# A change to a kernel

A Trainium2 kernel in raw Bass. Each change is traced through the code before it is run; then its result is given, and at the end why.

## The inputs

From the reference program:

~~~python
D_MODEL = 1024
BATCH = 1
SEQ = 256
DEPTH = 2
CHUNK = 64
N_EVEN = (DEPTH + 1) // 2
N_ODD = DEPTH // 2
EPS = 1e-6
NEG_INF = -1e30
HEAD_DIM = 64
A_HEADS = 8
A_KV_HEADS = 2
A_GROUP = A_HEADS // A_KV_HEADS
A_WINDOW = 128
A_WIN_CHUNKS = A_WINDOW // CHUNK
B_HEADS = 8
B_LEFT_CHUNKS = 8
B_MAX_REL = 256
A_Q_W = A_HEADS * HEAD_DIM
A_KV_W = A_KV_HEADS * HEAD_DIM
B_W = B_HEADS * HEAD_DIM
IN_W = A_Q_W + 2 * A_KV_W + 3 * B_W
IN_SPLITS = [A_Q_W, A_Q_W + A_KV_W, A_Q_W + 2 * A_KV_W, A_Q_W + 2 * A_KV_W + B_W, A_Q_W + 2 * A_KV_W + 2 * B_W]
MIX_W = A_Q_W + B_W
C_HEADS = 16
C_Q_LORA = 384
C_KV_LORA = 256
C_NOPE = 64
C_ROPE = 32
C_QK = C_NOPE + C_ROPE
C_V = 64
ROPE_THETA = 10000.0
Q_BLOCK = 128
D_FF = 2816
N_EXPERTS = 8
TOP_K = 2
EXPERT_FF = 3584
kernel_name = "hybrid_chunk_causal_swa_u2_mla_moe"
~~~

The reference program's inputs, by name, type and shape:

~~~text
x: float32 [1, 256, 1024]
ev_attn_norm: float32 [1, 1024]
ev_w_in: float32 [1, 1024, 2304]
ev_a_q_norm: float32 [1, 64]
ev_a_k_norm: float32 [1, 64]
ev_a_sinks: float32 [1, 8]
ev_b_q_norm: float32 [1, 64]
ev_b_k_norm: float32 [1, 64]
ev_b_rel_bias: float32 [1, 8, 513]
ev_w_out: float32 [1, 1024, 1024]
ev_ffn_norm: float32 [1, 1024]
ev_w_gate: float32 [1, 1024, 2816]
ev_w_up: float32 [1, 1024, 2816]
ev_w_down: float32 [1, 2816, 1024]
od_attn_norm: float32 [1, 1024]
od_w_dq: float32 [1, 1024, 384]
od_q_a_norm: float32 [1, 384]
od_w_uq: float32 [1, 384, 1536]
od_w_dkv: float32 [1, 1024, 288]
od_kv_a_norm: float32 [1, 256]
od_w_ukv: float32 [1, 256, 2048]
od_q_norm: float32 [1, 96]
od_k_norm: float32 [1, 96]
od_w_o: float32 [1, 1024, 1024]
od_ffn_norm: float32 [1, 1024]
od_router: float32 [1, 1024, 8]
od_e_gate: float32 [1, 8, 1024, 3584]
od_e_up: float32 [1, 8, 1024, 3584]
od_e_down: float32 [1, 8, 3584, 1024]
~~~

## The kernel

This version passes the check below. Parts that the changes do not touch are left out, as marked.

~~~python
from contextlib import ExitStack
import numpy as np
import concourse.bass as bass
from concourse import mybir
ALU = mybir.AluOpType
ACT = mybir.ActivationFunctionType
AX = mybir.AxisListType
F32 = mybir.dt.float32
F32R = mybir.dt.float32r
I32 = mybir.dt.int32
P = 128
D = 1024
KD = D // P
SEQ = 256
TB = SEQ // P
# ... lines 16 to 19 left out
A_HEADS, A_KV, B_HEADS = 8, 2, 8
IN_W = 2304
MAX_REL = 256
C_HEADS, C_NOPE, C_ROPE, C_V = 16, 64, 32, 64
C_QK = C_NOPE + C_ROPE
Q_LORA, KV_LORA = 384, 256
D_FF = 2816
N_EXP = 8
E_FF = 3584
CAP = 128
OVER = 3
SLOTS = N_EXP + OVER
NW = 512
RING = 7
PIECE = KD * NW
SPLITS = 4
QUARTER = PIECE // 4
LEAD = SPLITS
# ... lines 38 to 42 left out
C_ID, C_TRI, C_IOTA, C_DIST, C_MASK, C_ROT = 0, 128, 256, 384, 768, 1152
C_ALL = C_ROT + TB * 2 * C_ROPE
# ... lines 45 to 49 left out
    for b, at, keys in ((0, 0, P), (1, P, 2 * P)):
# ... lines 51 to 63 left out
def plan(w, last):
    pieces, quarters = [], []
    def add(stage, src, nk, n, place, kind="", c=0):
# ... lines 67 to 72 left out
    def cols(ap, c0, n):
# ... lines 74 to 94 left out
        for j, (stage, src, nk, n) in enumerate(small):
# ... lines 96 to 106 left out
def trunk(nc, a, out, last=4):
    x_in, const = a["x"], a["const"]
# ... lines 109 to 121 left out
    with ExitStack() as ctx:
        def sb(name, shape, dt=F32):
            return ctx.enter_context(nc.sbuf_tensor(name, shape, dt))
        def sem(name):
            return ctx.enter_context(nc.semaphore(name))
# ... lines 127 to 129 left out
        xres = sb("xres", [P, TB, D])
        h = sb("h", [P, TB, D])
        hT_hi = sb("hT_hi", [P, KD, SEQ], F32R)
        hT_lo = sb("hT_lo", [P, KD, SEQ], F32R)
        aT_hi = sb("aT_hi", [P, 5, SEQ], F32R)
        aT_lo = sb("aT_lo", [P, 5, SEQ], F32R)
# ... lines 136 to 138 left out
        cst = sb("cst", [P, C_ALL])
# ... lines 140 to 142 left out
        gq = sb("gq", [P, C_QK])
        gk = sb("gk", [P, C_QK])
        sinks = sb("sinks", [P, A_HEADS])
        eps = sb("eps", [P, 1])
        ss = sb("ss", [P, 68])
        rt = sb("rt", [P, 68])
        rinv = sb("rinv", [P, 68])
        nmax = sb("nmax", [P, 2, 4])
        mx = sb("mx", [P, 2, 2])
# ... lines 152 to 154 left out
        ident = cst[:, C_ID:C_ID + P]
        g_fwd = {0: 0, 1: 8, 2: 16, 3: 35}
        NORM = 66
# ... lines 158 to 165 left out
        acf = act_t[:, :, :].rearrange("p t n -> p (t n)")
# ... lines 167 to 170 left out
        kr_t = acf[:, 0:2 * C_ROPE].rearrange("p (m n) -> p m n", m=4)
        bias0 = scratch[:, 4608:4608 + B_HEADS * P].rearrange("p (h n) -> p h n", h=B_HEADS)
        bias1 = scratch[:, 5632:5632 + 2 * B_HEADS * P].rearrange("p (h n) -> p h n", h=B_HEADS)
        lat = y[:, 0:TB * Q_LORA].rearrange("p (t n) -> p t n", t=TB)
        lkv = gsf[:, 0:TB * (KV_LORA + C_ROPE)].rearrange("p (t n) -> p t n", t=TB)
        bank = [ctx.enter_context(nc.psum_tensor(f"bank{i}", [P, NW], F32)) for i in range(8)]
        arrived = [sem(f"arrived{i}") for i in range(RING)]
        hi_ready = sem("hi_ready")
        lo_ready = sem("lo_ready")
# ... lines 180 to 185 stand in the diff
        ones_set = sem("ones_set")
        gains_turned = sem("gains_turned")
# ... lines 188 to 192 left out
        h_ready = sem("h_ready")
# ... lines 194 to 208 left out
        braw_loaded = sem("braw_loaded")
# ... lines 210 to 264 left out
        def o_psum(g):
            r = 64 * (g % 2)
            return bank[6 + g % 2][r:r + 64, 0:SEQ]
        if last >= 4:
            route = sb("route", [P, 16, TB * N_EXP])
            pos_t = sb("pos_t", [P, TB, SLOTS + 1])
            gate_t = sb("gate_t", [P, TB, SLOTS])
            cnt = sb("cnt", [P, 4, N_EXP])
            ids_f = sb("ids_f", [P, 4])
            ids = sb("ids", [1, 4], I32)
            cur = sb("cur", [P, 3, TB])
# ... lines 276 to 282 stand in the diff
            gain_row_loaded = sem("gain_row_loaded")
            cur_ready = sem("cur_ready")
# ... lines 285 to 301 left out
            e_added = sem("e_added")
            e_once = sem("e_once")
        NORM_OF = {"in": 0, "dq": 2, "dkv": 2}
        X_ADDS = {0: 0, 1: 4, 2: 8, 3: 12}
# ... lines 306 to 313 stand in the diff
                   .then_inc(gains_loaded, 16)
            sp.dma_start(g_rows[G_QA:G_QA + 3, :], a["od_q_a_norm"][0].rearrange("(k p) -> k p", p=P))\
               .then_inc(gains_loaded, 16)
            sp.dma_start(g_rows[G_KVA:G_KVA + 2, :], a["od_kv_a_norm"][0].rearrange("(k p) -> k p", p=P))\
               .then_inc(gains_loaded, 16)
            for row, name in ((G_AQ, "ev_a_q_norm"), (G_AK, "ev_a_k_norm"), (G_BQ, "ev_b_q_norm"),
                              (G_BK, "ev_b_k_norm")):
                sp.dma_start(g_rows[row:row + 1, 0:HD], a[name]).then_inc(gains_loaded, 16)
            for row, name in ((G_CQ, "od_q_norm"), (G_CK, "od_k_norm")):
                sp.dma_start(g_rows[row:row + 1, 0:C_NOPE], a[name][:, 0:C_NOPE]).then_inc(gains_loaded, 16)
            for n, p in enumerate(pieces):
                before = [m for m in range(n) if pieces[m]["place"] == p["place"]]
                if before:
                    sp.wait_ge(lo_ready, pieces[before[-1]]["q1"])
                if p["stage"] == "ffn" and p["place"] >= 5 and all(pieces[m]["stage"] != "ffn" for m in before):
# ... lines 329 to 334 stand in the diff
                        src = a["od_e_down"][0, bass.ds(e, 1), c * NW:(c + 1) * NW, :].rearrange(
                            "o (k p) n -> p (o k) n", p=P)
                    else:
                        src = a["od_e_" + kind][0, bass.ds(e, 1), :, c * NW:(c + 1) * NW].rearrange(
                            "o (k p) n -> p (o k) n", p=P)
                    dst = ring[:, i % RING, :].rearrange("p (k n) -> p k n", k=src.shape[1])
                    sp.dma_start(dst, src).then_inc(arrived[i % RING], 16)
                for i, (kind, c) in enumerate(order):
                    if i < RING:
                        before = [m for m in range(len(pieces)) if pieces[m]["place"] == i]
                        sp.wait_ge(lo_ready, pieces[before[-1]]["q1"])
                        if i == 5:
                            sp.wait_ge(pv_done, HEADS)
                    else:
                        sp.wait_ge(lo_ready, NQ + 4 * (i - RING + 1))
                    load(0, i, kind, c)
                with sp.Fori(1, N_EXP) as e:
                    for i, (kind, c) in enumerate(order):
                        sp.wait_ge(lo_ready, e * EQ + (NQ + 4 * (i - RING + 1)))
# ... lines 354 to 359 stand in the diff
                        for i, (kind, c) in enumerate(order):
                            sp.wait_ge(lo_ready, o * EQ + (N_EXP * EQ + NQ + 4 * (i - RING + 1)))
                            load(e, i, kind, c)
                slots = over + N_EXP
                sp.wait_ge(lo_ready, slots * EQ + (NQ + 4 * (1 - RING)))
                load(0, 0, *order[0])
                sp.wait_ge(e_added, slots * 4 + 4)
            else:
                sp.wait_ge(x_added, 4 * last)
            sp.dma_start(out[0].rearrange("(t p) d -> p t d", p=P), xres[:, :, :]).then_inc(stored, 16)
            sp.wait_ge(stored, 16)
# ... lines 371 to 382 stand in the diff
            tri = cst[:, C_TRI:C_TRI + P]
            pe.matmul(bank[5][:, 0:8], tri, mask(0), start=True, stop=True)
# ... lines 385 to 388 left out
            pe.wait_ge(route_ready, 1)
            over = pe.value_load(ids[0:1, 3:4], min_val=0, max_val=OVER)
            slots = over + N_EXP
            pe.wait_ge(slot_ready, 1)
            def gather():
                for k in range(KD):
                    for t in range(TB):
                        mm = pe.matmul(bank[2 + k // 4][:, (k % 4) * P:(k % 4 + 1) * P],
                                       h[:, t, k * P:(k + 1) * P], oh[:, t, 0:CAP],
                                       start=(t == 0), stop=(t == 1))
                    if k % 4 == 3:
                        mm.then_inc(gathered, 1)
            def quarter(s, q):
# ... lines 402 to 405 left out
                for m in range(2):
                    at = m * NW
                    wh, wl = w_hi[:, place, at:at + NW], w_lo[:, place, at:at + NW]
                    if kind == "down":
                        half = slice(c % 2 * CAP, (c % 2 + 1) * CAP)
                        mm = three(bank[4 + m][:, :], aT_hi[:, j, half], aT_lo[:, j, half], wh, wl,
                                   c == 0 and j == 0, c == NCH - 1 and j == 3)
                    else:
                        k = 2 * j + m
                        b = 2 * (c % 2) + (kind == "up")
                        mm = three(bank[b][:, :], hT_hi[:, k, 0:CAP], hT_lo[:, k, 0:CAP], wh, wl,
                                   k == 0, k == KD - 1)
                mm.then_inc(quarter_used, 1)
            pe.wait_ge(h_ready, 1)
# ... lines 420 to 422 left out
            with pe.Fori(0, slots) as s:
                def turn(c):
                    pe.wait_ge(e_hidden, s * NCH + (c + 1))
                    for b in range(4):
                        mm = pe.transpose(bank[6 + c % 2][:, b * P:(b + 1) * P],
                                          y[:, (c % 2) * NW + b * P:(c % 2) * NW + (b + 1) * P], ident)
                    mm.then_inc(e_turned, 1)
                for i, (kind, c) in enumerate(order):
                    if kind != "down" and c == 1:
                        pe.wait_ge(e_added, s * 4 + (1 + (kind == "up")))
# ... lines 433 to 439 left out
                    if kind == "gate" and c == 0:
                        pe.wait_ge(slot_ready, s + 2)
                        pe.wait_ge(e_added, s * 4 + 4)
                        for t in range(TB):
                            mm = pe.transpose(bank[7][:, t * P:(t + 1) * P], oh[:, t, CAP:2 * CAP], ident)
                        mm.then_inc(weight_turned, 1)
# ... lines 446 to 455 left out
                for t in range(TB):
                    for half in range(2):
                        pe.matmul(bank[2 + 4 * t + half][:, :], wT[:, t, :],
                                  y[:, half * NW:(half + 1) * NW], start=True, stop=True).then_inc(combined, 1)
        @block.tensor
        def _(pe):
            def three(dst, hi, lo, whi, wlo, first, final):
                pe.matmul(dst, hi, whi, start=first, stop=False)
                pe.matmul(dst, lo, whi, start=False, stop=False)
                return pe.matmul(dst, hi, wlo, start=False, stop=final)
            def product(q, dst, s_hi, s_lo):
# ... lines 467 to 469 left out
                for k in range(k0, k0 + kn):
                    for t in range(TB):
                        for o in range(0, p["n"], NW):
                            m = min(NW, p["n"] - o)
                            at = (k - k0) * p["n"] + o
                            mm = three(dst(t, o // NW)[:, 0:m], s_hi(k, t), s_lo(k, t),
                                       w_hi[:, q % SPLITS, at:at + m], w_lo[:, q % SPLITS, at:at + m],
                                       *flags(p, k))
                mm.then_inc(quarter_used, 1)
                return mm
# ... lines 480 to 484 left out
            def sT(buf):
                return lambda k, t: buf[:, k, t * P:(t + 1) * P]
# ... lines 487 to 493 stand in the diff
                        for t in range(TB):
                            k = 2 * b + kk
                            at = kk * SEQ + t * P
                            mm = pe.transpose(bank[b][:, at:at + P], xres[:, t, k * P:(k + 1) * P], ident)
                    mm.then_inc(hT_turned, 1)
# ... lines 499 to 507 left out
            def attention(g0, g1):
                for i in range(g0, g1 + 4):
                    if i < g1:
# ... lines 511 to 515 left out
                        for j, src in enumerate((qs(0), qs(1), ks(0), ks(1))):
                            mm = pe.transpose(bank[i % 2][0:w, j * P:(j + 1) * P], src, ident)
                        mm.then_inc(qk_turned, 1)
# ... lines 519 to 530 left out
                    if g0 <= j < g1:
                        pe.wait_ge(p_ready, j + 1)
                        for m in range(3):
                            mm = pe.transpose(bank[4 + j % 2][:, m * P:(m + 1) * P],
                                              pn[:, j % 2, m * P:(m + 1) * P], ident)
                        mm.then_inc(p_turned, 1)
# ... lines 537 to 546 left out
            def ffn():
                chunks = max(pieces[n]["c"] for n in stage_pieces("ffn")) + 1
                width = [min(NW, D_FF - c * NW) for c in range(chunks)]
                def turn(c):
                    pe.wait_ge(hidden_ready, c + 1)
                    for b in range(width[c] // P):
                        for t in range(TB):
                            at = (b % 2) * SEQ + t * P
                            mm = pe.transpose(bank[2 * (c % 2) + b // 2][:, at:at + P],
                                              act_t[:, t, b * P:(b + 1) * P], ident)
                    mm.then_inc(hidden_turned, 1)
# ... lines 558 to 576 left out
            pe.wait_ge(consts_loaded, 16)
            pe.wait_ge(gains_loaded, 16 * 12)
            pe.transpose(bank[7][:, 0:43], g_rows[:, :], ident[0:43, 0:43]).then_inc(gains_turned, 1)
            turn_norm(0)
            pe.wait_ge(hT_lo_ready, KD)
# ... lines 582 to 586 left out
            if last >= 2:
                turn_norm(1)
                pe.wait_ge(hT_lo_ready, 2 * KD)
                ffn()
            if last >= 3:
                turn_norm(2)
                pe.wait_ge(hT_lo_ready, 3 * KD)
# ... lines 594 to 596 left out
                for k in range(5):
                    for t in range(TB):
                        src = lat[:, t, k * P:(k + 1) * P] if k < 3 else lkv[:, t, (k - 3) * P:(k - 2) * P]
                        mm = pe.transpose(bank[k // 2][:, (k % 2) * SEQ + t * P:(k % 2) * SEQ + (t + 1) * P],
                                          src, ident)
                mm.then_inc(lat_turned, 1)
                pe.wait_ge(lat_lo, 5)
                projection("uq", sT(aT_hi), sT(aT_lo))
                projection("ukv", lambda k, t: aT_hi[:, 3 + k, t * P:(t + 1) * P],
                           lambda k, t: aT_lo[:, 3 + k, t * P:(t + 1) * P])
# ... lines 607 to 610 left out
                projection("o", sT(hT_hi), sT(hT_lo))
            if last >= 4:
                experts_pe(pe, three, turn_norm)
        def experts_act(act, norm):
            act.wait_ge(gain_row_loaded, 32)
# ... lines 616 to 621 stand in the diff
            over = act.value_load(ids[0:1, 3:4], min_val=0, max_val=OVER)
            slots = over + N_EXP
            def take_gathered(first):
                for m in range(2):
                    act.wait_ge(gathered, first + m)
                    act.activation(hT_hi[:, 4 * m:4 * m + 4, 0:CAP],
# ... lines 628 to 630 left out
            for q in range(LEAD - 1):
# ... lines 632 to 636 left out
            with act.Fori(0, slots) as s:
# ... lines 638 to 649 left out
                for i, (kind, c) in enumerate(order):
                    for j in range(4):
                        if kind == "down" and c == NCH - 2 and j == 3:
                            turned(NCH - 1)
                        split(4 * i + j + LEAD - 1)
                    if kind == "gate":
                        act.wait_ge(quarter_used, s * EQ + (NQ + 4 * (i + 1)))
                        act.activation(gsf[:, (c % 2) * NW:(c % 2 + 1) * NW], bank[2 * (c % 2)][:, :], ACT.Silu)\
# ... lines 658 to 660 left out
                    if kind == "gate" and c:
                        turned(c - 1)
                act.wait_ge(quarter_used, s * EQ + (NQ + EQ))
# ... lines 664 to 676 stand in the diff
                ins.then_inc(act_step, 1)
                act.wait_ge(act_step, step[0])
            split = [0]
            def split_to(q1):
                while split[0] < min(q1, NQ):
                    q = split[0]
                    n, k0, kn = quarters[q]
                    p = pieces[n]
                    if k0 == 0:
                        act.wait_ge(arrived[p["place"]], 16 * (p["turn"] + 1))
                    if q >= SPLITS:
                        act.wait_ge(quarter_used, q - SPLITS + 1)
                    m = kn * p["n"]
                    at = k0 * p["n"]
# ... lines 691 to 696 stand in the diff
                for k in range(KD):
                    if k % 2 == 0:
                        act.wait_ge(hT_turned, 4 * n + k // 2 + 1)
# ... lines 700 to 706 stand in the diff
                for t in range(TB):
                    sq = act.activation(h[:, t, :], xres[:, t, :], ACT.Square, accum_out=ss[:, NORM + t:NORM + t + 1])
                link(sq)
                act.activation(rt[:, NORM:NORM + TB], ss[:, NORM:NORM + TB], ACT.Sqrt, bias=eps[:, 0:1],
                               scale=1.0 / D).then_inc(norm_sqrt, 1)
            def projection(stage, then=None):
                for i, c in stage_lin(stage):
                    p = pieces[c["piece"]]
                    for q in range(p["q0"], p["q1"]):
                        split_to(q + LEAD)
# ... lines 717 to 726 left out
            def attention(g0, g1):
                act.wait_ge(rows_loaded, 48)
                for i in range(g0, g1 + 4):
# ... lines 730 to 756 left out
                    if g0 <= j < g1:
                        act.wait_ge(pv_done, j + 1)
                        act.activation(o_place(hT_hi, j), o_psum(j), ACT.Copy).then_inc(o_hi, 1)
# ... lines 760 to 810 left out
            if last >= 3:
# ... lines 812 to 834 left out
                for dst, src in ((hf[:, 0:16 * C_QK], qc[:, 0, :]), (gsf[:, 0:10 * C_QK], qc[:, 1, 0:10 * C_QK]),
                                 (y[:, 0:6 * C_QK], qc[:, 1, 10 * C_QK:])):
                    act.activation(dst, src, ACT.Square).then_inc(squared, 1)
# ... lines 838 to 856 left out
        def rope(eng, t, buf, link):
            half = C_ROPE // 2
# ... lines 859 to 864 left out
            tmp = buf.rearrange("p (m h n) -> p m h n", m=4, h=C_HEADS)
            for m, (u, w) in enumerate(((q1, cos), (q2, sin), (q2, cos), (q1, sin))):
                o = eng.tensor_tensor(tmp[:, m], u, w, ALU.mult)
            link(o)
            eng.tensor_tensor(q1, tmp[:, 0], tmp[:, 1], ALU.subtract)
            return eng.tensor_tensor(q2, tmp[:, 2], tmp[:, 3], ALU.add)
        def experts_dve(dve, norm, link):
            R = lambda i: route[:, i, :].rearrange("p (t e) -> p t e", e=N_EXP)
            dve.wait_ge(gain_row_loaded, 32)
# ... lines 874 to 883 stand in the diff
            wide = lambda v: v.unsqueeze(2).to_broadcast([P, TB, N_EXP])
            for n, (src, hot, top) in enumerate(((1, 2, 10), (3, 4, 11))):
                m = route[:, top, 0:TB]
                first = route[:, top, TB:2 * TB]
                link(dve.tensor_reduce(m, R(src), AX.X, ALU.max))
                link(dve.tensor_tensor(R(5), R(src), wide(m), ALU.is_equal))
                link(dve.tensor_tensor(R(5), R(5), R(14), ALU.mult))
                link(dve.tensor_reduce(first, R(5), AX.X, ALU.min))
                link(dve.tensor_tensor(R(hot), R(14), wide(first), ALU.is_equal))
                if n == 0:
                    link(dve.scalar_tensor_tensor(R(3), R(2), -3e38, R(1), ALU.mult, ALU.add))
# ... lines 895 to 904 stand in the diff
            link(dve.reciprocal(w1, w1))
            link(dve.tensor_tensor(w2, route[:, 13, 0:TB], w1, ALU.mult))
            dve.tensor_tensor(R(6), R(2), wide(w1), ALU.mult)
            link(dve.tensor_tensor(R(7), R(4), wide(w2), ALU.mult))
            link(dve.tensor_tensor(R(6), R(6), R(7), ALU.add))
            dve.wait_ge(counted, 1)
            link(dve.tensor_tensor(R(8), bank[5][:, 0:TB * N_EXP].rearrange("p (t e) -> p t e", e=N_EXP), R(0),
                                   ALU.mult))
            link(dve.tensor_tensor(R(8), R(8), R(0), ALU.add))
# ... lines 914 to 939 stand in the diff
            iota = cst[:, C_IOTA:C_IOTA + CAP]
            for t in range(TB):
                o = dve.tensor_scalar(oh[:, t, 0:CAP], iota, pos_t[:, t, 0:1], None, ALU.is_equal)
            o.then_inc(slot_ready, 1)
            def take_gathered(first):
                for m in range(2):
                    dve.wait_ge(e_hi, first + m)
                    dve.tensor_tensor(hT_lo[:, 4 * m:4 * m + 4, 0:CAP],
                                      bank[2 + m][:, :].rearrange("p (a n) -> p a n", a=4),
                                      hT_hi[:, 4 * m:4 * m + 4, 0:CAP].bitcast(F32), ALU.subtract).then_inc(e_lo, 1)
            take_gathered(1)
            for q in range(LEAD - 1):
                dve.wait_ge(hi_ready, NQ + q + 1)
                place = (NQ + q) % SPLITS
                dve.tensor_tensor(w_lo[:, place, :], ring[:, 0, q * QUARTER:(q + 1) * QUARTER],
# ... lines 955 to 960 stand in the diff
                    dve.wait_ge(hi_ready, s * EQ + (NQ + q + 1))
                    dve.tensor_tensor(w_lo[:, place, :], ring[:, i % RING, j * QUARTER:(j + 1) * QUARTER],
                                      w_hi[:, place, :].bitcast(F32), ALU.subtract).then_inc(lo_ready, 1)
                def turned(c):
                    dve.wait_ge(e_aT_hi, s * NCH + (c + 1))
                    half = slice(c % 2 * CAP, (c % 2 + 1) * CAP)
                    dve.tensor_tensor(aT_lo[:, 0:4, half], bank[6 + c % 2][:, :].rearrange("p (a n) -> p a n", a=4),
                                      aT_hi[:, 0:4, half].bitcast(F32), ALU.subtract).then_inc(e_aT_lo, 1)
                dve.tensor_copy(cur[:, 0, :].unsqueeze(2), pos_t[:, :, bass.ds(s, 1)])
                dve.tensor_copy(cur[:, 1, :].unsqueeze(2), gate_t[:, :, bass.ds(s, 1)])
                dve.tensor_copy(cur[:, 2, :].unsqueeze(2), pos_t[:, :, bass.ds(s + 1, 1)]).then_inc(cur_ready, 1)
# ... lines 972 to 997 left out
                dve.tensor_copy(y[:, NW:2 * NW], bank[5][:, :]).then_inc(y_dve, 1)
                for t in range(TB):
                    for half in range(2):
                        xs = xres[:, t, half * NW:(half + 1) * NW]
                        dve.wait_ge(combined, s * 4 + (2 * t + half + 1))
                        dve.tensor_tensor(xs, xs, bank[2 + 4 * t + half][:, :], ALU.add).then_inc(e_added, 1)
        @block.vector
        def _(dve):
            step = [0]
            def link(ins):
                step[0] += 1
                ins.then_inc(dve_step, 1)
                dve.wait_ge(dve_step, step[0])
            split = [0]
            def split_to(q1):
                while split[0] < min(q1, NQ):
                    q = split[0]
                    n, k0, kn = quarters[q]
                    p = pieces[n]
                    m = kn * p["n"]
                    at = k0 * p["n"]
                    dve.wait_ge(hi_ready, q + 1)
                    dve.tensor_tensor(w_lo[:, q % SPLITS, 0:m], ring[:, p["place"], at:at + m],
                                      w_hi[:, q % SPLITS, 0:m].bitcast(F32), ALU.subtract).then_inc(lo_ready, 1)
                    split[0] += 1
            def norm(n):
                if n == 0:
                    dve.wait_ge(gains_turned, 1)
                    link(dve.tensor_copy(g_cols[:, :], bank[7][:, 0:43]))
                    dve.tensor_scalar(g_cols[:, G_AQ:G_AQ + 1], g_cols[:, G_AQ:G_AQ + 1], HD ** -0.5, None, ALU.mult)
                    dve.tensor_scalar(g_cols[:, G_BQ:G_BQ + 1], g_cols[:, G_BQ:G_BQ + 1], HD ** -0.5, None, ALU.mult)\
                       .then_inc(gain_cols_ready, 1)
                    dve.wait_ge(gain_cols_ready, 1)
                for k in range(KD):
                    dve.wait_ge(hT_hi_ready, KD * n + 2 * (k // 2) + 2)
# ... lines 1033 to 1038 stand in the diff
            def projection(stage, then=None):
                for i, c in stage_lin(stage):
                    p = pieces[c["piece"]]
                    for q in range(p["q0"], p["q1"]):
                        split_to(q + LEAD)
                    dve.wait_ge(quarter_used, p["q1"])
                    if not c["add"]:
                        d, src = dest[stage](1, c["j"], c["n"]), bank[5 + 2 * (i % 2)][:, 0:c["n"]]
                        if stage in NORM_OF:
                            o = dve.tensor_scalar(d, src, rinv[:, NORM + 1:NORM + 2], None, ALU.mult)
                        else:
                            o = dve.tensor_copy(d, src)
# ... lines 1051 to 1053 left out
                    else:
                        for t in range(TB):
                            xs = xres[:, t, c["j"] * NW:(c["j"] + 1) * NW]
# ... lines 1057 to 1062 stand in the diff
                        b = j % 2
                        dve.wait_ge(exp_ready, j + 1)
                        if j >= 2:
                            dve.wait_ge(p_turned, j - 1)
                        if j < A_HEADS:
                            link(dve.tensor_tensor(esum[:, b, 0:2], esum[:, b, 0:2], esum[:, b, 2:4], ALU.add))
                        link(dve.reciprocal(den[:, b, :], esum[:, b, 0:2]))
                        dve.tensor_scalar(pn[:, b, 0:P], sc[:, b, 0:P], den[:, b, 0:1], None, ALU.mult)
                        dve.tensor_scalar(pn[:, b, P:LANES], sc[:, b, P:LANES], den[:, b, 1:2], None, ALU.mult)\
# ... lines 1072 to 1118 left out
            def ffn():
                for n in stage_pieces("ffn"):
# ... lines 1121 to 1126 left out
                    if p["kind"] == "up":
                        dve.wait_ge(quarter_used, p["q1"])
                        dve.wait_ge(silu_ready, c + 1)
                        for t in range(TB):
                            o = dve.scalar_tensor_tensor(act_t[:, t, 0:p["n"]], bank[2 - 2 * (c % 2) + t][:, 0:p["n"]],
                                                         rinv[:, NORM + t:NORM + t + 1], gs[:, t, 0:p["n"]],
                                                         ALU.mult, ALU.mult)
# ... lines 1134 to 1137 left out
                for half in range(2):
                    for t in range(TB):
                        xs = xres[:, t, half * NW:(half + 1) * NW]
# ... lines 1141 to 1147 stand in the diff
                if j == 1:
                    for t in range(TB):
                        dve.wait_ge(squared, t + 1)
                        o = dve.tensor_reduce(ss[:, 10 * t:10 * t + 10],
                                              hf[:, 640 * t:640 * t + 640].rearrange("p (h n) -> p h n", n=HD),
                                              AX.X, ALU.add)
# ... lines 1154 to 1169 left out
                if j == 4:
                    dve.wait_ge(head_sqrt, 2)
                    dve.reciprocal(rinv[:, 20:52], rt[:, 20:52]).then_inc(head_rinv, 1)
# ... lines 1173 to 1178 left out
            if last >= 3:
# ... lines 1180 to 1183 left out
                dve.reciprocal(rinv[:, 2:6], rt[:, 2:6]).then_inc(lat_rinv, 1)
# ... lines 1185 to 1190 left out
                for t in range(TB):
                    cos, sin = (cst[:, C_ROT + 64 * t + c:C_ROT + 64 * t + c + 16] for c in (0, C_ROPE))
                    src = lkv[:, t, KV_LORA:]
# ... lines 1194 to 1209 left out
                rope(dve, 0, acf, link).then_inc(queries_ready, 1)
                def key_sums(j):
                    if j == 0:
                        dve.tensor_reduce(ss[:, 0:16], hf[:, 0:1536].rearrange("p (h n) -> p h n", n=C_QK),
                                          AX.X, ALU.add).then_inc(head_ss, 1)
# ... lines 1215 to 1233 left out
                dve.reciprocal(rinv[:, 32:64], rt[:, 32:64]).then_inc(head_rinv, 1)
                dve.reciprocal(rinv[:, 0:32], rt[:, 0:32]).then_inc(dve_rinv, 1)
                dve.wait_ge(dve_rinv, 1)
                link(dve.tensor_scalar(rinv[:, 0:32], rinv[:, 0:32], C_QK ** -0.5, None, ALU.mult))
                attention(HEADS0, HEADS)
                projection("o")
            if last >= 4:
                experts_dve(dve, norm, link)
# ... lines 1242 to 1248 stand in the diff
                o = pool.tensor_tensor(raw, raw, m, ALU.add)
            o.then_inc(bias_ready, 1)
            pool.wait_ge(head_rinv, 1)
            for t in range(TB):
                v = proj[:, t, B_K:B_V].rearrange("p (h n) -> p h n", n=HD)
                r = rinv[:, 28 + 16 * t:36 + 16 * t]
                o = pool.tensor_tensor(v, v, r.unsqueeze(2).to_broadcast([P, B_HEADS, HD]), ALU.mult)
            o.then_inc(normed_pool, 1)
            step = [0]
            def link(ins):
# ... lines 1259 to 1264 stand in the diff
                        pool.wait_ge(qk_turned, HEADS0 + c - KBUFS + 1)
                    b = (HEADS0 + c) % KBUFS
                    for t in range(TB):
                        r = rinv[:, 32 + 16 * t + c:33 + 16 * t + c]
                        pool.tensor_scalar(kbuf[:, b, t, 0:C_NOPE], kv[:, t, c * 128:c * 128 + C_NOPE], r, None,
                                           ALU.mult)
                        o = pool.tensor_scalar(kbuf[:, b, t, C_NOPE:], kr[:, t, :], r, None, ALU.mult)
                    o.then_inc(k_ready, 1)
                pool.wait_ge(rows_loaded, 48)
# ... lines 1274 to 1279 left out
            if last >= 4:
                pool.wait_ge(pv_done, HEADS)
# ... lines 1282 to 1287 stand in the diff
        "od_q_a_norm", "od_w_uq", "od_w_dkv", "od_kv_a_norm", "od_w_ukv", "od_q_norm", "od_k_norm", "od_w_o",
        "od_ffn_norm", "od_router", "od_e_gate", "od_e_up", "od_e_down"]
def kernel(**inputs):
# ... lines 1291 to 1295 left out
    given["const"] = constants()
# ... lines 1297 to 1303 left out
~~~

## The check

Each version is built for the chip and then run in the instruction-level simulator with its race detector on. The run must end, and the outputs must be finite and agree with the reference within bounds. A version can fail by a data race, a semaphore race, a deadlock, NaN or inf, wrong values, a read of memory that it has not written, or a refusal by the build. The simulator fills memory that was never written with NaN and refuses most reads of bytes that still belong to an earlier tile.

## Change 1, to the kernel above

~~~diff
--- before.py
+++ after.py
@@ -180,6 +180,7 @@
         quarter_used = sem("quarter_used")
         x_loaded = sem("x_loaded")
         consts_loaded = sem("consts_loaded")
+        tables_loaded = sem("tables_loaded")
         rows_cleared = sem("rows_cleared")
         rows_loaded = sem("rows_loaded")
         gains_loaded = sem("gains_loaded")
@@ -276,7 +277,10 @@
             oh = act_t
             wT = act_t[:, :, 2 * CAP:2 * CAP + P]
             router = y[:, 0:KD * N_EXP]
+            logitsT = y[0:N_EXP, NW:NW + SEQ]
             logits_done = sem("logits_done")
+            logits_copied = sem("logits_copied")
+            spare_ready = sem("spare_ready")
             mask_ready = sem("mask_ready")
             counted = sem("counted")
             route_ready = sem("route_ready")
@@ -306,8 +310,11 @@
         block = ctx.enter_context(nc.Block())
         @block.sync
         def _(sp):
-            sp.dma_start(xres[:, :, :], x_in[0].rearrange("(t p) d -> p t d", p=P)).then_inc(x_loaded, 16)
-            sp.dma_start(cst[:, :], const).then_inc(consts_loaded, 16)
+            sp.dma_start(cst[:, 0:C_DIST], const[:, 0:C_DIST]).then_inc(consts_loaded, 16)
+            for half in range(2):
+                cols = slice(half * NW, (half + 1) * NW)
+                sp.dma_start(xres[:, :, cols], x_in[0].rearrange("(t p) d -> p t d", p=P)[:, :, cols])\
+                  .then_inc(x_loaded, 16)
             sp.wait_ge(rows_cleared, 1)
             for n, name in enumerate(("ev_attn_norm", "ev_ffn_norm", "od_attn_norm", "od_ffn_norm")):
                 sp.dma_start(g_rows[g_fwd[n]:g_fwd[n] + KD, :], a[name][0].rearrange("(k p) -> k p", p=P))\
@@ -329,6 +336,8 @@
                     sp.wait_ge(pv_done, HEADS0)
                 dst = ring[:, p["place"], 0:p["nk"] * p["n"]].rearrange("p (k n) -> p k n", k=p["nk"])
                 sp.dma_start(dst, p["src"]).then_inc(arrived[p["place"]], 16)
+                if n == 0:
+                    sp.dma_start(cst[:, C_DIST:], const[:, C_DIST:]).then_inc(tables_loaded, 16)
             if last >= 4:
                 def load(e, i, kind, c):
                     if kind == "down":
@@ -354,6 +363,7 @@
                         load(e, i, kind, c)
                 sp.wait_ge(route_ready, 1)
                 over = sp.value_load(ids[0:1, 3:4], min_val=0, max_val=OVER)
+                sp.wait_ge(spare_ready, 1)
                 with sp.If(over > 0):
                     with sp.Fori(0, over) as o:
                         e = sp.value_load(ids[0:1, bass.ds(o, 1)], min_val=0, max_val=N_EXP - 1)
@@ -371,12 +381,15 @@
         def experts_pe(pe, three, turn_norm):
             turn_norm(3)
             pe.wait_ge(hT_lo_ready, 4 * KD)
+            for k in range(KD):
+                es = slice(k * N_EXP, (k + 1) * N_EXP)
+                mm = three(bank[4][0:N_EXP, 0:SEQ], aT_hi[:, 0, es], aT_lo[:, 0, es], hT_hi[:, k, :], hT_lo[:, k, :],
+                           k == 0, k == KD - 1)
+            mm.then_inc(logits_done, 1)
+            pe.wait_ge(logits_copied, 1)
             for t in range(TB):
-                for k in range(KD):
-                    cols = slice(t * P, (t + 1) * P)
-                    mm = three(bank[4][:, t * N_EXP:(t + 1) * N_EXP], hT_hi[:, k, cols], hT_lo[:, k, cols],
-                               aT_hi[:, 0, k * N_EXP:(k + 1) * N_EXP], aT_lo[:, 0, k * N_EXP:(k + 1) * N_EXP],
-                               k == 0, k == KD - 1)
+                mm = pe.transpose(bank[4][:, SEQ + t * N_EXP:SEQ + (t + 1) * N_EXP],
+                                  logitsT[:, t * P:(t + 1) * P], ident[0:N_EXP, 0:N_EXP])
             mm.then_inc(logits_done, 1)
             pe.wait_ge(mask_ready, 1)
             mask = lambda t: route[:, 0, t * N_EXP:(t + 1) * N_EXP]
@@ -487,7 +500,7 @@
             def turn_norm(n):
                 for b in range(4):
                     if n == 0:
-                        pe.wait_ge(x_loaded, 16)
+                        pe.wait_ge(x_loaded, 16 * (b // 2 + 1))
                     else:
                         pe.wait_ge(x_added, X_ADDS[n] - 2 * TB + TB * (b // 2 + 1))
                     for kk in range(2):
@@ -616,6 +629,7 @@
             act.activation(aT_hi[:, 0, 0:KD * N_EXP], router, ACT.Copy)\
                .then_inc(e_once, 1)
             norm(3)
+            act.activation(ids_f[:, 2:3], eps[:, 0:1], ACT.Exp)
             act.wait_ge(mask_ready, 1)
             act.activation(route[:, 13, 0:TB], route[:, 12, 0:TB], ACT.Exp).then_inc(e_once, 1)
             act.wait_ge(route_ready, 1)
@@ -664,13 +678,6 @@
                 act.activation(y[:, 0:NW], bank[4][:, :], ACT.Copy).then_inc(y_act, 1)
         @block.scalar
         def _(act):
-            for dst, keys in ((bias0, P), (bias1, 2 * P)):
-                src = bass.AP(a["ev_b_rel_bias"].tensor, MAX_REL + 1 - P,
-                              [[1, P], [2 * MAX_REL + 1, B_HEADS], [1, keys]])
-                act.dma_start(dst, src).then_inc(braw_loaded, 16)
-            act.dma_start(sinks[:, :], a["ev_a_sinks"].to_broadcast([P, A_HEADS])).then_inc(rows_loaded, 16)
-            act.dma_start(gq[:, :], a["od_q_norm"].to_broadcast([P, C_QK])).then_inc(rows_loaded, 16)
-            act.dma_start(gk[:, :], a["od_k_norm"].to_broadcast([P, C_QK])).then_inc(rows_loaded, 16)
             step = [0]
             def link(ins):
                 step[0] += 1
@@ -691,6 +698,14 @@
                     act.activation(w_hi[:, q % SPLITS, 0:m], ring[:, p["place"], at:at + m], ACT.Copy)\
                        .then_inc(hi_ready, 1)
                     split[0] += 1
+            def load_rows():
+                for dst, keys in ((bias0, P), (bias1, 2 * P)):
+                    src = bass.AP(a["ev_b_rel_bias"].tensor, MAX_REL + 1 - P,
+                                  [[1, P], [2 * MAX_REL + 1, B_HEADS], [1, keys]])
+                    act.dma_start(dst, src).then_inc(braw_loaded, 16)
+                act.dma_start(sinks[:, :], a["ev_a_sinks"].to_broadcast([P, A_HEADS])).then_inc(rows_loaded, 16)
+                act.dma_start(gq[:, :], a["od_q_norm"].to_broadcast([P, C_QK])).then_inc(rows_loaded, 16)
+                act.dma_start(gk[:, :], a["od_k_norm"].to_broadcast([P, C_QK])).then_inc(rows_loaded, 16)
             def norm(n):
                 if n == 0:
                     act.wait_ge(gain_cols_ready, 1)
@@ -700,7 +715,9 @@
                     act.activation(hT_hi[:, k, :], bank[k // 2][:, (k % 2) * SEQ:(k % 2 + 1) * SEQ], ACT.Copy,
                                    scale=g_cols[:, g_fwd[n] + k:g_fwd[n] + k + 1]).then_inc(hT_hi_ready, 1)
                 if n == 0:
-                    act.wait_ge(x_loaded, 16)
+                    split_to(LEAD)
+                    load_rows()
+                    act.wait_ge(x_loaded, 32)
                     act.wait_ge(ones_set, 1)
                 else:
                     act.wait_ge(x_added, X_ADDS[n])
@@ -874,10 +891,16 @@
             dve.wait_ge(e_once, 1)
             dve.tensor_tensor(aT_lo[:, 0, 0:KD * N_EXP], router, aT_hi[:, 0, 0:KD * N_EXP].bitcast(F32), ALU.subtract)
             norm(3)
+            for t in range(TB):
+                o = dve.scalar_tensor_tensor(h[:, t, :], xres[:, t, :], rinv[:, NORM + t:NORM + t + 1], acf[:, 0:D],
+                                             ALU.mult, ALU.mult)
+            o.then_inc(h_ready, 1)
             dve.wait_ge(logits_done, 1)
+            dve.tensor_copy(logitsT, bank[4][0:N_EXP, 0:SEQ]).then_inc(logits_copied, 1)
+            dve.wait_ge(logits_done, 2)
             for t in range(TB):
                 es = slice(t * N_EXP, (t + 1) * N_EXP)
-                o = dve.tensor_scalar(route[:, 1, es], bank[4][:, es], rinv[:, NORM + t:NORM + t + 1], None, ALU.mult)
+                o = dve.tensor_scalar(route[:, 1, es], bank[4][:, SEQ + t * N_EXP:SEQ + (t + 1) * N_EXP], rinv[:, NORM + t:NORM + t + 1], None, ALU.mult)
             link(o)
             below = cst[:, C_IOTA:C_IOTA + N_EXP].unsqueeze(1).to_broadcast([P, TB, N_EXP])
             link(dve.tensor_scalar(R(14), below, -float(N_EXP), None, ALU.add))
@@ -895,10 +918,6 @@
             dve.tensor_tensor(R(0), R(2), R(4), ALU.add)
             dve.tensor_tensor(route[:, 12, 0:TB], route[:, 11, 0:TB], route[:, 10, 0:TB], ALU.subtract)\
                .then_inc(mask_ready, 1)
-            for t in range(TB):
-                o = dve.scalar_tensor_tensor(h[:, t, :], xres[:, t, :], rinv[:, NORM + t:NORM + t + 1], acf[:, 0:D],
-                                             ALU.mult, ALU.mult)
-            o.then_inc(h_ready, 1)
             dve.wait_ge(e_once, 2)
             w1, w2 = route[:, 15, 0:TB], route[:, 15, TB:2 * TB]
             link(dve.tensor_scalar(w1, route[:, 13, 0:TB], 1.0, None, ALU.add))
@@ -914,26 +933,11 @@
             link(dve.tensor_scalar(R(8), R(8), -1.0, None, ALU.add))
             link(dve.tensor_copy(cnt[:, 0, :], bank[5][:, 16:24]))
             link(dve.tensor_scalar(cnt[:, 1, :], cnt[:, 0, :], float(CAP) + 0.5, None, ALU.is_gt))
-            link(dve.memset(cnt[:, 2, :], 0.0))
-            for e in range(1, N_EXP):
-                link(dve.tensor_tensor(cnt[:, 2, e:e + 1], cnt[:, 2, e - 1:e], cnt[:, 1, e - 1:e], ALU.add))
             dve.tensor_copy(pos_t[:, :, 0:N_EXP], R(8))
             dve.memset(pos_t[:, :, SLOTS:], -1.0)
             dve.tensor_copy(gate_t[:, :, 0:N_EXP], R(6))
-            for o in range(OVER):
-                link(dve.tensor_scalar(cnt[:, 3, :], cnt[:, 2, :], float(o), None, ALU.is_equal))
-                link(dve.tensor_tensor(cnt[:, 3, :], cnt[:, 3, :], cnt[:, 1, :], ALU.mult))
-                pick = cnt[:, 3, :].unsqueeze(1).to_broadcast([P, TB, N_EXP])
-                link(dve.scalar_tensor_tensor(R(9), R(8), 1.0 - CAP, pick, ALU.add, ALU.mult))
-                link(dve.tensor_reduce(pos_t[:, :, N_EXP + o], R(9), AX.X, ALU.add))
-                link(dve.tensor_scalar(pos_t[:, :, N_EXP + o], pos_t[:, :, N_EXP + o],
-                                       -1.0, None, ALU.add))
-                link(dve.tensor_tensor(R(9), R(6), pick, ALU.mult))
-                link(dve.tensor_reduce(gate_t[:, :, N_EXP + o], R(9), AX.X, ALU.add))
-                link(dve.tensor_tensor(cnt[:, 3, :], cnt[:, 3, :], cst[:, C_IOTA:C_IOTA + N_EXP], ALU.mult))
-                link(dve.tensor_reduce(ids_f[:, o:o + 1], cnt[:, 3, :], AX.X, ALU.add))
             link(dve.tensor_reduce(ids_f[:, 3:4], cnt[:, 1, :], AX.X, ALU.add))
-            dve.tensor_copy(ids[0:1, :], ids_f[0:1, :]).then_inc(route_ready, 1)
+            dve.tensor_copy(ids[0:1, 3:4], ids_f[0:1, 3:4]).then_inc(route_ready, 1)
             dve.wait_ge(route_ready, 1)
             over = dve.value_load(ids[0:1, 3:4], min_val=0, max_val=OVER)
             slots = over + N_EXP
@@ -955,6 +959,7 @@
                                   w_hi[:, place, :].bitcast(F32), ALU.subtract).then_inc(lo_ready, 1)
             dve.memset(ids_f[:, 0:1], 0.0).then_inc(e_added, 4)
             with dve.Fori(0, slots) as s:
+                dve.wait_ge(spare_ready, 1)
                 def split(q):
                     i, j = q // 4, q % 4
                     place = (NQ + q) % SPLITS
@@ -1033,6 +1038,8 @@
                     dve.scalar_tensor_tensor(hT_lo[:, k, :], bank[k // 2][:, (k % 2) * SEQ:(k % 2 + 1) * SEQ],
                                              g_cols[:, g_fwd[n] + k:g_fwd[n] + k + 1], hT_hi[:, k, :].bitcast(F32),
                                              ALU.mult, ALU.subtract).then_inc(hT_lo_ready, 1)
+                if n == 0:
+                    split_to(LEAD)
                 dve.wait_ge(norm_sqrt, n + 1)
                 dve.reciprocal(rinv[:, NORM:NORM + TB], rt[:, NORM:NORM + TB]).then_inc(rinv_ready, 1)
                 dve.wait_ge(rinv_ready, n + 1)
@@ -1057,6 +1064,7 @@
                             dve.tensor_tensor(xs, xs, bank[4 + 2 * (i % 2) + t][:, :], ALU.add).then_inc(x_added, 1)
             def attention(g0, g1):
                 dve.wait_ge(rows_loaded, 48)
+                dve.wait_ge(tables_loaded, 16)
                 for i in range(g0, g1 + 4):
                     j = i - 3
                     if g0 <= j < g1:
@@ -1141,7 +1149,7 @@
                         dve.tensor_tensor(xs, xs, bank[4 + 2 * t + half][:, :], ALU.add).then_inc(x_added, 1)
             dve.memset(eps[:, :], EPS)
             dve.memset(ones[:, :], 1.0).then_inc(ones_set, 1)
-            dve.wait_ge(x_loaded, 16)
+            dve.wait_ge(x_loaded, 32)
             dve.wait_ge(consts_loaded, 16)
             norm(0)
             def in_sums(j):
@@ -1242,7 +1250,7 @@
         @block.gpsimd
         def _(pool):
             pool.memset(g_rows[:, :], 1.0).then_inc(rows_cleared, 1)
-            pool.wait_ge(consts_loaded, 16)
+            pool.wait_ge(tables_loaded, 16)
             pool.wait_ge(braw_loaded, 32)
             for raw, c0, keys in ((bias0, C_MASK, P), (bias1, C_MASK + P, 2 * P)):
                 m = cst[:, c0:c0 + keys][:, ::-1].unsqueeze(1).to_broadcast([P, B_HEADS, keys])
@@ -1259,6 +1267,10 @@
                 step[0] += 1
                 ins.then_inc(pool_step, 1)
                 pool.wait_ge(pool_step, step[0])
+            def row_sum(dst, src, tmp):
+                link(pool.tensor_tensor(tmp[:, :, 0:4], src[:, :, 0:4], src[:, :, 4:8], ALU.add))
+                link(pool.tensor_tensor(tmp[:, :, 4:6], tmp[:, :, 0:2], tmp[:, :, 2:4], ALU.add))
+                return pool.tensor_tensor(dst.unsqueeze(2), tmp[:, :, 4:5], tmp[:, :, 5:6], ALU.add)
             if last >= 3:
                 def make_k(c):
                     if c >= KBUFS:
@@ -1282,6 +1294,24 @@
                 pool.dma_start(acf[:, 0:D], a["od_ffn_norm"].to_broadcast([P, D])).then_inc(gain_row_loaded, 16)
                 pool.dma_start(router.rearrange("p (k e) -> p k e", e=N_EXP),
                                a["od_router"][0].rearrange("(k p) e -> p k e", p=P)).then_inc(gain_row_loaded, 16)
+                R = lambda i: route[:, i, :].rearrange("p (t e) -> p t e", e=N_EXP)
+                pool.wait_ge(route_ready, 1)
+                link(pool.memset(cnt[:, 2, :], 0.0))
+                for e in range(1, N_EXP):
+                    link(pool.tensor_tensor(cnt[:, 2, e:e + 1], cnt[:, 2, e - 1:e], cnt[:, 1, e - 1:e], ALU.add))
+                for o in range(OVER):
+                    link(pool.tensor_scalar(cnt[:, 3, :], cnt[:, 2, :], float(o), None, ALU.is_equal))
+                    link(pool.tensor_tensor(cnt[:, 3, :], cnt[:, 3, :], cnt[:, 1, :], ALU.mult))
+                    pick = cnt[:, 3, :].unsqueeze(1).to_broadcast([P, TB, N_EXP])
+                    link(pool.tensor_scalar(R(9), R(8), 1.0 - CAP, None, ALU.add))
+                    link(pool.tensor_tensor(R(9), R(9), pick, ALU.mult))
+                    link(row_sum(pos_t[:, :, N_EXP + o], R(9), R(3)))
+                    link(pool.tensor_scalar(pos_t[:, :, N_EXP + o], pos_t[:, :, N_EXP + o], -1.0, None, ALU.add))
+                    link(pool.tensor_tensor(R(9), R(6), pick, ALU.mult))
+                    link(row_sum(gate_t[:, :, N_EXP + o], R(9), R(3)))
+                    link(pool.tensor_tensor(cnt[:, 3, :], cnt[:, 3, :], cst[:, C_IOTA:C_IOTA + N_EXP], ALU.mult))
+                    link(row_sum(ids_f[:, o:o + 1], cnt[:, 3:4, :], cnt[:, 0:1, :]))
+                pool.tensor_copy(ids[0:1, 0:OVER], ids_f[0:1, 0:OVER]).then_inc(spare_ready, 1)
     return
 _INS = ["x", "ev_attn_norm", "ev_w_in", "ev_a_q_norm", "ev_a_k_norm", "ev_a_sinks", "ev_b_q_norm", "ev_b_k_norm",
         "ev_b_rel_bias", "ev_w_out", "ev_ffn_norm", "ev_w_gate", "ev_w_up", "ev_w_down", "od_attn_norm", "od_w_dq",
~~~

### Trace

1. The diff in order.
- New sem `tables_loaded`; `cst` splits at `C_DIST`=384.
- New `logitsT = y[0:8, 512:768]`, sems `logits_copied` and `spare_ready`.
- SP: `cst[:, 0:384]` first, then `xres` as two 512-column DMAs, each `.then_inc(x_loaded, 16)`; table columns 384 on go after piece 0.
- SP waits `spare_ready` before the overflow loop.
- PE: logits transposed in `bank[4][0:8, 0:256]`, then turned back to columns 256 to 271.
- `turn_norm(0)` waits `16 * (b // 2 + 1)`.
- ACT: dummy Exp into `ids_f[:, 2:3]`; row loads move into `load_rows` after `split_to(LEAD)`; full wait becomes 32.
- DVE: `h` moves earlier, logits copied, overflow bookkeeping removed, `spare_ready` waited inside the loop, `split_to(LEAD)` in norm 0, `tables_loaded` in attention, `x_loaded` 32.
- Pool: waits `tables_loaded`; takes over the bookkeeping in `cnt`, `R(3)`, `R(9)`, `pos_t`, `gate_t`, `ids_f`, `ids`.

2. Are all table readers covered? Pool's mask additions follow `pool.wait_ge(tables_loaded, 16)`. DVE's rotary reads at `C_ROT` come under `last >= 3`, after DVE has gone through attention with `dve.wait_ge(tables_loaded, 16)`. Columns 0 to 383 hold ident, tri and iota, and come under `consts_loaded`. Some attention lines are left out, so their table reads cannot be checked.

3. Is the half-by-half `x_loaded` wait sound? SP issues half 0 (columns 0 to 511) and half 1 (512 to 1023) back to back, with no wait between. Each adds 16 to the one semaphore.
PE at b=0 and b=1 waits `x_loaded >= 16 * (0 + 1) = 16`, then transposes `xres[:, t, k * P:(k + 1) * P]` for k=0 to 3, all in half 0. At b=2 and b=3 it waits 32 and reads k=4 to 7.
With outer dims of 128 partitions, each DMA runs on 16 SDMA engines, each posting its own +1. The Trainium skill's DMA page states that when two DMAs in flight share a semaphore, early engine completions of the second can fill the first's count, and that completion is not FIFO per issuing engine. So 16 may be, for example, 12 increments from half 0 and 4 from half 1, with part of half 0 still not landed.

4. Does another line close this? Before `turn_norm(0)`, PE waits `consts_loaded` 16, `gains_loaded` 192, and issues the gains transpose. `gains_loaded` counts 12 other DMAs, issued later by SP on the same queue. All their increments having arrived is no completion of the earlier `x` halves: ring order does not order completion across DMAs, and a smaller DMA may run on fewer engines. SP never waits on `x_loaded`. Nothing on PE distinguishes the two DMAs' increments. The earlier form had one DMA and waits for 16, which only that DMA could meet. The wait for 16 can now be met by different increments.

5. Do the other full-count waits share the fault? ACT and DVE wait 32, the total of both. `rows_loaded` 48, `braw_loaded` 32 and `gain_row_loaded` 32 are totals as well, and `tables_loaded` has one DMA. The wait for 16 on `x_loaded` stands out.

6. Does the moved splitting make a cycle? ACT's `split_to(LEAD)` handles q=0 to 3. With `q >= SPLITS` false for all, it needs only arrived pieces. SP reaches piece 0 after `rows_cleared`, set by Pool's first instruction. DVE's four splits wait `hi_ready` 1 to 4, which ACT gives before its sqrt; DVE reaches them after its `hT_lo` work, which needs only ACT's earlier `hT_hi`. `load_rows` follows without a wait, so Pool's `braw_loaded` is met. No cycle.

7. Are the new logits sound? `three` has stationary `aT_hi[:, 0, es]` of 8 columns and moving `hT_hi[:, k, :]` of 256, giving `[8, 256]`. DVE copies `bank[4][0:8, 0:256]` to SBUF after `logits_done` 1; PE writes the bank again only after `logits_copied`; DVE reads columns 256 to 271 after `logits_done` 2. Ident `[0:8, 0:8]` matches the `[8, 128]` input. `router` occupies y columns 0 to 63, disjoint from 512 to 767.

8. Is the earlier `h` write safe? It comes after `norm(3)`, which waits `norm_sqrt`, posted by the ACT instruction after ACT's Square scratch writes to `h` and their `link`. `acf` has its `gain_row_loaded` wait. Closed.

9. Does Pool's bookkeeping meet DVE's writes? Pool starts at `route_ready` 1 and needs neither PSUM nor a free-axis reduction; `row_sum` does 8 to 4 to 2 to 1 by linked adds. `pos_t` and `gate_t` columns 8 to 10 are disjoint from DVE's `pos_t[:, t, 0:1]` read, and the loop reads them after `spare_ready`.
`ids_f` is different. Pool writes `ids_f[:, 0:1]` for o=0 and later copies `ids_f[0:1, 0:3]` into `ids`. DVE, after `route_ready` too, runs `dve.memset(ids_f[:, 0:1], 0.0).then_inc(e_added, 4)` before the loop, while `dve.wait_ge(spare_ready, 1)` is the first line inside it.
DVE's waits up to that memset are on `e_hi` and `hi_ready`, from ACT, and no `pool_step` is among them. Pool does not wait on `e_added`. So this write-write pair, and Pool's read of the byte, are unordered: a data race, which could also turn a spare expert id into 0.

10. The ACT dummy in `ids_f[:, 2:3]`: a later ACT Exp posts `e_once` 2, DVE waits on it before `route_ready`, and Pool starts after that. ScalarE is strict FIFO, so this pair is ordered.

11. Weighing. Two faults stand: the `x_loaded >= 16` wait with two DMAs in flight on one semaphore, and the unordered `ids_f[:, 0:1]` writes of DVE and Pool. The first is met at the opening of the kernel, before any norm; the second only in the expert stage. The expected first failure is the semaphore race, with the data race the alternative should same-queue DMA increments be taken as ordered.

Verdict before the run: it fails with a semaphore race (chance of passing: 5 in 100).

### Result

The version failed with a semaphore race.

~~~text
SemaphoreRace: PE (I-518) waits for semaphore $110 x_loaded >= 16, which can be met by SP (I-53) (incremented it to 16) and also by SP (I-54) (incremented it to 32): on hardware the wait may pass after either.
~~~

## Trying a fix

Step 3 found this: PE's wait `x_loaded >= 16` (I-518) can be met by SP I-53 or I-54, the two half loads. A semaphore per half separates them. Step 9's `ids_f[:, 0:1]` race is mended too: DVE's memset moves to column 3, which Pool never touches.

~~~diff
--- before.py
+++ after.py
@@ -180,4 +180,5 @@
         quarter_used = sem("quarter_used")
         x_loaded = sem("x_loaded")
+        x_rest = sem("x_rest")
         consts_loaded = sem("consts_loaded")
         tables_loaded = sem("tables_loaded")
@@ -315,5 +316,5 @@
                 cols = slice(half * NW, (half + 1) * NW)
                 sp.dma_start(xres[:, :, cols], x_in[0].rearrange("(t p) d -> p t d", p=P)[:, :, cols])\
-                  .then_inc(x_loaded, 16)
+                  .then_inc((x_loaded, x_rest)[half], 16)
             sp.wait_ge(rows_cleared, 1)
             for n, name in enumerate(("ev_attn_norm", "ev_ffn_norm", "od_attn_norm", "od_ffn_norm")):
@@ -501,5 +502,5 @@
                 for b in range(4):
                     if n == 0:
-                        pe.wait_ge(x_loaded, 16 * (b // 2 + 1))
+                        pe.wait_ge((x_loaded, x_rest)[b // 2], 16)
                     else:
                         pe.wait_ge(x_added, X_ADDS[n] - 2 * TB + TB * (b // 2 + 1))
@@ -718,5 +719,6 @@
                     split_to(LEAD)
                     load_rows()
-                    act.wait_ge(x_loaded, 32)
+                    act.wait_ge(x_loaded, 16)
+                    act.wait_ge(x_rest, 16)
                     act.wait_ge(ones_set, 1)
                 else:
@@ -958,5 +960,5 @@
                 dve.tensor_tensor(w_lo[:, place, :], ring[:, 0, q * QUARTER:(q + 1) * QUARTER],
                                   w_hi[:, place, :].bitcast(F32), ALU.subtract).then_inc(lo_ready, 1)
-            dve.memset(ids_f[:, 0:1], 0.0).then_inc(e_added, 4)
+            dve.memset(ids_f[:, 3:4], 0.0).then_inc(e_added, 4)
             with dve.Fori(0, slots) as s:
                 dve.wait_ge(spare_ready, 1)
@@ -1150,5 +1152,6 @@
             dve.memset(eps[:, :], EPS)
             dve.memset(ones[:, :], 1.0).then_inc(ones_set, 1)
-            dve.wait_ge(x_loaded, 32)
+            dve.wait_ge(x_loaded, 16)
+            dve.wait_ge(x_rest, 16)
             dve.wait_ge(consts_loaded, 16)
             norm(0)
~~~

Each half now has its own semaphore with one DMA, so 16 can only mean that half has landed; ACT and DVE wait for both. DVE's memset follows its own wait on `route_ready`, posted by the copy that read `ids_f` column 3, and Pool copies only columns 0 to 2. One more semaphore is needed, which should fit. The main risk is a further fault in left-out lines, such as a table read by an engine without the `tables_loaded` wait. Chance of passing: 82 in 100.

The patched version passed the check.

The pass confirms that the count of 16 on each half's semaphore has one source; the patched version was not run on a chip. The patch cures the fault and keeps PE's separate wait for half 0; ACT and DVE wait for both halves, as they did before the patch. It costs one semaphore. The memset hunk was never run alone, so the pass does not prove that it was needed.

## Why change 1 failed

The rule is that DMA engines finish independently, so DMAs in flight on one semaphore can fill each other's count; the Trainium skill's DMA page gives it. Before the change one DMA loaded `xres`, and the waits on `x_loaded` were all for 16.

The second fault's rule is that two engines' writes to the same bytes need a wait between them, and `spare_ready` is waited on only after DVE's memset.

By the skill page a chip could transpose stale `xres` too, unless a gain load runs on all 16 engines, since its increment on each engine lands only after that engine's earlier writes (not run).

The trace in hindsight. Step 3 decided it; step 4 found that no other wait closes it, and the check agrees. Step 4 leaves out that a later DMA's increment on an engine lands only after that engine's earlier writes, so its claim for the chip depends on how many engines the gain loads use. Those over several rows span at most 8 partition rows and so use at most 8 engines; how the one-row loads are spread is not settled by the printed code.

Step 2 rests partly on left-out lines: DVE's first call of `attention`, before the rotary reads, is not printed; the printed `attention(HEADS0, HEADS)` comes after them.

The race in step 9 follows from the printed lines, but no message names it. The patched version lacks it, since the memset there writes `ids_f[:, 3:4]`. The failed run settles only the `x_loaded` doubt.

To carry over. When one DMA is split in two so that a consumer can start on the first part, give each part its own semaphore, or order the later part's increments after the partial wait or after the increments it counts. With both parts in flight and nothing to order them, a shared count is safe only as their total.
